# A change to a kernel

A Trainium2 kernel in raw Bass. Each change is traced through the code before it is run; then its result is given, and at the end why.

## The inputs

From the reference program:

~~~python
D_MODEL = 1024
BATCH = 1
SEQ = 1024
DEPTH = 2
GRID_W = 64
CTX_LEN = 256
N_EVEN = (DEPTH + 1) // 2
N_ODD = DEPTH // 2
EPS = 1e-6
ROPE_BASE = 10000.0
BLOCK = 128
F_GROUPS = 4
F_GROUP_DIM = 128
F_WIDTH = F_GROUPS * F_GROUP_DIM
MLA_HEADS = 8
MLA_NOPE = 64
MLA_ROPE = 32
MLA_V = 64
MLA_Q_RANK = 384
MLA_KV_RANK = 256
MLA_WIDTH = MLA_HEADS * MLA_V
MLA_SCALE = 1.0 / math.sqrt(MLA_NOPE + MLA_ROPE)
EVEN_SPLITS = (F_WIDTH, F_WIDTH, MLA_Q_RANK, MLA_KV_RANK, MLA_ROPE, MLA_WIDTH)
EVEN_IN = sum(EVEN_SPLITS)
KV_COL0 = 2 * F_WIDTH + MLA_Q_RANK
KV_COL1 = KV_COL0 + MLA_KV_RANK + MLA_ROPE
EVEN_OUT = F_WIDTH + MLA_WIDTH
GQA_HEADS = 16
GQA_KV_HEADS = 4
GQA_GROUP = GQA_HEADS // GQA_KV_HEADS
GQA_HEAD_DIM = 64
WINDOW = 128
GQA_Q = GQA_HEADS * GQA_HEAD_DIM
GQA_KV = GQA_KV_HEADS * GQA_HEAD_DIM
GQA_WIDTH = GQA_Q
GQA_SCALE = 1.0 / math.sqrt(GQA_HEAD_DIM)
ODD_SPLITS = (GQA_Q, GQA_KV, GQA_KV, GQA_WIDTH)
ODD_IN = sum(ODD_SPLITS)
N_EVEN_2 = (DEPTH + 1) // 2
def setup_inputs(seed=0):
    out = dict(first_inputs(seed))
    for name, value in second_inputs(seed + 1).items():
        if name != "x":
            out[name + "_2"] = value
    return out
def setup_inputs(seed=0):
    import zlib
    import numpy as np
    out = dict(_drawn_inputs(seed))
    spreads = {}
    factors = {'norm_g': 7.305,
     'e_q_norm': 8.0,
     'e_kv_norm': 8.0,
     'o_sink': 8.0,
     'lru_b_a_2': 64.0,
     'lru_b_x_2': 49.539}
    for name, (base, spread) in spreads.items():
        noise = np.random.default_rng([zlib.crc32(name.encode()), seed]).standard_normal(out[name].shape)
        drawn = base * np.exp(spread * noise) if base else spread * noise
        out[name] = __import__('jax').numpy.asarray(drawn.astype(out[name].dtype))
    for name, factor in factors.items():
        out[name] = (out[name] * factor).astype(out[name].dtype)
    return out
~~~

## The kernel

This version passes the check below. Parts that the changes do not touch are left out, as marked.

~~~python
from contextlib import ExitStack
import math
import numpy as np
import concourse.bass as bass
from concourse import mybir
F32 = mybir.dt.float32
F32R = mybir.dt.float32r
BF16 = mybir.dt.bfloat16
U32 = mybir.dt.uint32
ALU = mybir.AluOpType
ACT = mybir.ActivationFunctionType
AX_X = mybir.AxisListType.X
P = 128
D = 1024
KT = D // P
S = 1024
CTX = 256
NL, NCT = S // P, CTX // P
NT = NL + NCT
COLS = S + CTX
# ... lines 21 to 32 left out
HH = 4
LRU_AFTER = (2, 5, 8, 11)
# ... lines 35 to 40 left out
WS = 3
WSLOT = KT * 512
# ... lines 43 to 102 left out
        self.own, self.ins, self.sem = own, ins, None
    def then_inc(self, sem, n):
        self.ins.then_inc(sem, n)
        self.own.count[sem.name] = self.own.count.get(sem.name, 0) + n
        self.sem, self.at = sem, self.own.count[sem.name]
        return self
class InOrder:
    def __init__(self, eng, step):
        self.eng, self.step, self.last, self.count = eng, step, None, {}
# ... lines 112 to 120 left out
def build(nc, A, out):
    with ExitStack() as ctx:
        def sb(name, shape, dt=F32):
# ... lines 124 to 127 left out
        with ExitStack() as twins:
            HT_R, MIXT_R, W_R, WORK_R = [
# ... lines 130 to 132 left out
        HT = sb("HT", [P, KT * COLS])
        MIXT = sb("MIXT", [P, KT, COLS])
        W = sb("W", [P, WS, WSLOT])
        WORK = sb("WORK", [P, 18200])
# ... lines 137 to 149 left out
        HTv = HT[:, :].rearrange("p (k c) -> p k c", k=KT)
        def work(off, n):
            return WORK[:, off:off + n]
# ... lines 153 to 161 left out
        HTR = HT_R[:, :].rearrange("p (k c) -> p k c", k=KT)
# ... lines 163 to 169 left out
        w_in = [sem(f"w_in{i}") for i in range(WS)]
# ... lines 171 to 174 left out
        unit_ready = sem("unit_ready")
        ev = {"act": sem("act_evicted"), "dve": sem("dve_evicted")}
# ... lines 177 to 192 left out
        w_high = sem("w_high")
        w_low = sem("w_low")
        h_high = sem("h_high")
        h_low = sem("h_low")
# ... lines 197 to 201 left out
        logs_ready = sem("logs_ready")
        units, by_index, n_by = {}, [], {"act": 0, "dve": 0}
        ring = {"size": BANKS, "next": 0}
        last_in_bank = [None] * BANKS
        def bank_is_free(pe, bank):
            if last_in_bank[bank] is not None:
                by, n = last_in_bank[bank]
                pe.wait_ge(ev[by], n)
# ... lines 210 to 223 left out
        def view(eng, key):
            u, _, _, bank = units[key]
            eng.wait_ge(unit_ready, u + 1)
            return PS[:, bank * 512:(bank + 1) * 512]
        def take(eng, key, by):
            assert units[key][1] == by, (key, by)
            return view(eng, key)
        def pe_read(eng, key):
            eng.wait_ge(unit_ready, units[key][0] + 1)
        def landed(eng, *keys):
            for key in keys:
                _, b, n, _ = units[key]
                eng.wait_ge(ev[b], n)
        def rows_by_tile(w, c0, c1):
            return w.rearrange("(k p) n -> p k n", p=P)[:, :, c0:c1]
# ... lines 239 to 241 left out
        r_in, r_out = A["even_w_in_2"][0], A["even_w_out_2"][0]
        h_in, h_out = A["odd_w_in_2"][0], A["odd_w_out_2"][0]
        chunks = []
        def add(name, src):
            chunks.append((name, src))
# ... lines 247 to 258 left out
        for name, w in (("e_out", e_out),):
            for n in range(2):
                add(f"{name}{n}", rows_by_tile(w, 512 * n, 512 * n + 512))
        for name, c0 in (("g_gate0", 1536), ("g_gate1", 2048), ("g_kv", 1024), ("g_q0", 0), ("g_q1", 512)):
            add(name, rows_by_tile(o_in, c0, c0 + 512))
        for n in range(2):
            add(f"o_out{n}", rows_by_tile(o_out, 512 * n, 512 * n + 512))
        for name, c0 in (("r_gate", 1024), ("s_gate", 3072), ("r_qk", 0), ("r_v", 512), ("s_q", 1536),
                         ("s_k", 2048), ("s_v", 2560)):
            add(name, rows_by_tile(r_in, c0, c0 + 512))
# ... lines 269 to 276 stand in the diff
        def slot_view(n):
            _, src = chunks[n]
            k, w = src.shape[1], src.shape[2]
            return W[:, n % WS, 0:k * w].rearrange("p (k n) -> p k n", k=k)
        def weights(eng, name):
            n = chunk_at[name]
            loads = sum(src is not None for _, src in chunks[n % WS:n + 1:WS])
            eng.wait_ge(w_in[n % WS], 16 * loads)
            return slot_view(n)
        def by_k(ap):
            return ap.rearrange("p (k n) -> p k n", k=KT)
        out_chunks = [None, "e_out", "o_out", "r_out", "h_out"]
        w_hi = lambda n: by_k(WORK_R[:, 9728 + WSLOT * n:9728 + WSLOT * (n + 1)])
        r_hi = lambda n: by_k(WORK_R[:, 5888 + WSLOT * n:5888 + WSLOT * (n + 1)])
        split = {}
        for name in ("e_out", "o_out"):
            for n in range(2):
                split[f"{name}{n}"] = (w_hi(n), None)
        for name, n, was in (("r_gate", 0, None), ("s_gate", 1, None), ("r_qk", 0, "r_gate"), ("r_v", 1, "s_gate"),
                             ("s_q", 0, "r_qk"), ("s_k", 1, "r_v")):
# ... lines 297 to 316 stand in the diff
        split_at = {(b, i): n for n, (b, i) in enumerate(k for k in bounds if k[0])}
        TG = [(0, 256), (256, 768), (768, 1280)]
        TGL = TG[1:]
# ... lines 320 to 347 left out
        mla.P = [work(3840, 1280), work(5120, 1280)]
        mla.PT = [work(6400, 1280), work(15616, 1280)]
        mla.O = [work(16896, 512), work(17408, 512)]
        gqa.P = [work(11776, 640), work(12416, 640)]
        gqa.PT = [work(13056, 640), work(13696, 640)]
        gqa.O = [work(14336, 1024), work(15360, 1024)]
        stick.P = [HT[:, 2048:3072], HT[:, 3072:4096]]
# ... lines 355 to 393 left out
        SV = work(9984, 4096).rearrange("p (t n) -> p t n", t=NL)
# ... lines 395 to 401 stand in the diff
        XC = work(0, 4096).rearrange("p (k c) -> p k c", k=LT)
# ... lines 403 to 409 stand in the diff
        HDN, HQN = len(HD), len(HQK)
        HAT = [HT[:, 6144:6656], HT[:, 6656:7168]]
        HQI, HKD, HKN = HT[:, 7168:7680], HT[:, 7680:8192], HT[:, 8192:8704]
        HS = HT[:, 8704:9216].rearrange("p (h c) -> p h c", h=HH)
# ... lines 414 to 421 left out
        def _(pe):
# ... lines 423 to 428 left out
            def finish_unit(ins):
                ins.then_inc(unit_ready, 1)
            def project_t(key, w, f, c0, c1, by, k_rows=KT, src=None, m=P):
                bank = open_unit(pe, key, by)
                src = HTv if src is None else src
                for k in range(k_rows):
                    last = mm(bank[0:m, 0:c1 - c0], w[:, k, f:f + m], src[:, k, c0:c1], start=k == 0, stop=k == k_rows - 1)
                finish_unit(last)
                return last
            def project_n(key, t, w, f0, f1, by, k_rows=KT, src=None):
                bank = open_unit(pe, key, by)
                src = HTv if src is None else src
                for k in range(k_rows):
                    last = mm(bank[:, 0:f1 - f0], src[:, k, t * P:(t + 1) * P], w[:, k, f0:f1], start=k == 0, stop=k == k_rows - 1)
# ... lines 443 to 470 stand in the diff
                bank = open_unit(pe, key, by)
                for n, a in enumerate(ins_):
                    last = nc.tensor.transpose(bank[0:m, n * P:n * P + a.shape[0]], a, IDENT[0:a.shape[0], 0:a.shape[0]])
                finish_unit(last)
            def wait_h(b, c0, c1):
                for i in tiles_of(c0, c1):
                    landed(pe, ("xt", b, i, 0), ("xt", b, i, 1))
# ... lines 478 to 482 left out
            def modulation(l):
                if l == 0:
                    pe.wait_ge(silu_ready, 1)
                for m in range(7):
                    if m < 6:
# ... lines 488 to 493 left out
                        pe.sem_inc(unit_ready, 1)
# ... lines 495 to 515 left out
            def boundary(b, name):
# ... lines 517 to 521 left out
                for n, i in enumerate(tiles):
                    pe.wait_ge(mix_low, split_at[b, i] + 1)
                    for half in range(2):
                        bank = open_unit(pe, ("y", b, i, half), "dve" if b < 3 else "act")
                        c = slice(i * P, (i + 1) * P)
                        for k in range(KT):
                            if n == 0:
                                slab_split(f"{name}{half}", k)
                            high, low = HTR[:, k, c], MIXT_R[:, k, c]
# ... lines 531 to 534 left out
                        if i == tiles[-1]:
                            done_with(last, f"{name}{half}")
                            pe.wait_ge(w_used, used[0])
                            pe.sem_inc(unit_ready, 1)
# ... lines 539 to 545 left out
            def end_chunk(name):
                assert chunk_at[name] == used[0], name
                used[0] += 1
                pe.sem_inc(w_used, 1)
# ... lines 550 to 606 left out
            def gate(name):
# ... lines 608 to 613 left out
                pe.wait_ge(unit_ready, len(by_index))
# ... lines 615 to 621 left out
            pe.wait_ge(unit_ready, len(by_index))
# ... lines 623 to 653 left out
            pe.wait_ge(unit_ready, len(by_index))
# ... lines 655 to 669 left out
            pe.wait_ge(unit_ready, len(by_index))
# ... lines 671 to 685 left out
            pe.wait_ge(unit_ready, len(by_index))
            end_chunk("kvb")
            wqb = weights(pe, "qb")
            def mla_q(t):
                for half in range(2):
                    project_n(("qn", t, half), t, wqb, 384 * half, 384 * half + 384, "dve", k_rows=3, src=QAT)
                if t == NT - 1:
                    pe.wait_ge(unit_ready, len(by_index))
# ... lines 694 to 723 left out
            for n, name in enumerate(("g_gate0", "g_gate1")):
# ... lines 725 to 730 left out
                pe.wait_ge(unit_ready, len(by_index))
# ... lines 732 to 741 left out
            pe.wait_ge(unit_ready, len(by_index))
            end_chunk("g_kv")
            wq2 = [weights(pe, "g_q0"), weights(pe, "g_q1")]
            def gqa_q(t):
                for half in range(2):
                    project_n(("gq", t, half), t + NCT, wq2[half], 0, 512, "dve")
                if t == NL - 1:
                    pe.wait_ge(unit_ready, len(by_index))
# ... lines 750 to 787 left out
            pe.sem_inc(layer_done, 1)
            boundary(2, "o_out")
# ... lines 790 to 803 stand in the diff
                    bank = open_unit(pe, ("rs", u), "dve")
                    for h in range(RH):
                        last = mm(bank[:, h * P:(h + 1) * P], RKT[:, h // 2, :], RT[u % 2][:, h, :], start=True, stop=True)
                    finish_unit(last)
                if 2 <= t:
# ... lines 809 to 815 stand in the diff
                    u = t - 1
                    landed(pe, ("rs", u), ("rv", u))
# ... lines 818 to 834 left out
            pe.wait_ge(unit_ready, len(by_index))
            end_chunk("r_qk")
            end_chunk("r_v")
# ... lines 838 to 848 stand in the diff
            pe.sem_inc(layer_done, 1)
            def stick_scores(j, t, h, sc):
# ... lines 851 to 868 left out
            boundary(3, "r_out")
            def lru_gates(ct):
                pe.wait_ge(gw_in, 16 * 16)
                pe.wait_ge(dve_to_pe, 4 + ct)
                for gate in range(2):
# ... lines 874 to 896 stand in the diff
                    if t == 0:
                        pe.wait_ge(dve_to_pe, 8)
                    k, q = HK[:, t], HQ[:, t]
# ... lines 900 to 921 left out
            def hg_state(t):
                landed(pe, ("hkn", t))
                bank = open_unit(pe, ("hkv", t), "dve")
                for h in range(HH):
# ... lines 926 to 932 stand in the diff
                    hg_level(t, LEVELS)
# ... lines 934 to 942 left out
        def _(act):
# ... lines 944 to 948 left out
            def from_dve():
                got[0] += 1
                act.wait_ge(to_act, got[0])
            def give(ins):
                ins.then_inc(to_dve, 1)
# ... lines 954 to 968 left out
            for a, r, src in rows:
                act.dma_start(RAW[r:r + src.shape[0], a, :], src).then_inc(rows_in, 16)
            landed(act, "vc")
            f(SC[:, :, 0], VC[:, VA["c"]:VA["c"] + KT], ACT.Silu)
            f(SC[:, :, 1], VC[:, VA["c_ctx"]:VA["c_ctx"] + KT], ACT.Silu).then_inc(silu_ready, 1)
# ... lines 974 to 992 left out
            def y_rows(b, i):
                n = bound_at[b, i]
                for half in range(2):
                    bank = take(act, ("y", b, i, half), "act")
                    f(JUNK[:, 0:512], bank, ACT.Square, accum_out=SM[:, 4 + half:5 + half])
                    f(YB[n % 2][:, half * 512:(half + 1) * 512], bank, ACT.Copy).then_inc(ev["act"], 1)
                from_dve()
                give(f(SM[:, 7:8], SM[:, 6:7], ACT.Sqrt, scale=1.0 / D, bias=EPSC[:, :]))
            def split_high(name):
                high, was = split[name]
# ... lines 1003 to 1016 stand in the diff
                    c = slice(i * P, (i + 1) * P)
                    f(HTR[:, :, c], MIXT[:, :, c], ACT.Copy).then_inc(mix_high, 1)
                if b:
                    act.wait_ge(layer_done, closes[b])
                    high_parts(tiles[0])
                    for half in range(2):
                        split_high(f"{out_chunks[b]}{half}")
# ... lines 1024 to 1038 left out
            def silu_gate(name, kt0, groups):
                for c0, c1 in groups:
                    for q in range(4):
                        bank = take(act, (name, q, c0), "act")
                        f(MIXT[:, kt0 + q, c0:c1], bank[:, 0:c1 - c0], ACT.Silu).then_inc(ev["act"], 1)
            def copy_unit(key, dst, n, rows=P):
                bank = take(act, key, "act")
                f(dst, bank[0:rows, 0:n] if len(dst.shape) == 2 else bank[0:rows, 0:n].rearrange("p (h c) -> p h c", h=dst.shape[1]),
                  ACT.Copy).then_inc(ev["act"], 1)
# ... lines 1048 to 1082 left out
            for n, (tag, ka) in enumerate([("l", k) for k in range(NL)] + [("c", k) for k in range(NCT)]):
# ... lines 1084 to 1086 left out
                for gp in range(2):
                    bank = take(act, ("fp", tag, ka, gp), "act")
                    f(FP[n % 2][:, 2 * gp:2 * gp + 2, :, :].rearrange("p g r c -> p (g r c)"), bank, ACT.Copy).then_inc(ev["act"], 1)
            for n in range(NT + 1):
# ... lines 1091 to 1095 left out
                if n:
# ... lines 1097 to 1101 left out
                    f(KPT[64:96, c], bank[64:96, 256:384], ACT.Copy).then_inc(ev["act"], 1)
# ... lines 1103 to 1113 left out
            silu_gate("g_gate0", 0, TGL)
            silu_gate("g_gate1", 4, TGL)
            act.wait_ge(stream_out, 2)
            for n in range(NT):
                copy_unit(("gkt", n), KT2[:, :, n * P:(n + 1) * P], 512)
            def gqa_qt(t):
                for half in range(2):
                    copy_unit(("gqt", t, half), QT2[t % 2][:, 4 * half:4 * half + 4, :], 512)
# ... lines 1122 to 1132 stand in the diff
            silu_gate("s_gate", 4, TGL)
            split_high("r_v")
            def head_rms(key, junk):
                bank = view(act, key)
# ... lines 1137 to 1139 left out
                give(f(SM[:, 36:40], SM[:, 32:36], ACT.Sqrt, scale=1.0 / P, bias=EPSC[:, :]))
# ... lines 1141 to 1153 left out
            for name, dst, scale in (("s_q", SQT, S_SCALE), ("s_k", SKT, 1.0)):
                split_high("s_k" if name == "s_q" else "s_v")
                for c0, c1 in TGL:
                    for q in (1, 3):
                        bank = take(act, (name, q, c0), "act")
                        f(dst[:, q, c0 - CTX:c1 - CTX], bank, ACT.Copy, scale=scale).then_inc(ev["act"], 1)
# ... lines 1160 to 1162 left out
            def stick_a(j):
# ... lines 1164 to 1170 left out
                give(f(a, a, ACT.Ln, bias=1.0))
            def stick_b(j):
                n = n_keys(stick, stick.jobs[j][0])
                act.wait_ge(s_free, j + 1)
                f(stick.P[j % 2][:, 0:n], SR[j % 2][:, 0:n], ACT.Exp).then_inc(p_ready, 1)
# ... lines 1176 to 1185 stand in the diff
            f(SM[:, 44:48], SM[:, 44:48], ACT.Ln, bias=1.0)
            give(f(SM[:, 60:64], SM[:, 56:60], ACT.Exp))
            from_dve()
            give(f(SM[:, 72:76], SM[:, 68:72], ACT.Ln))
            def lru_gates(ct):
                if ct >= 2:
                    act.wait_ge(lru_done, ct - 1)
                for gate in range(2):
                    b0 = VB["b_a" if gate == 0 else "b_x"] + ct
                    for half in range(2):
                        bank = take(act, ("lg", ct, gate, half), "act")
                        dst = LR[ct % 2][:, half * 512:half * 512 + 512] if gate == 0 else LX[:, ct, half * 512:half * 512 + 512]
                        f(dst, bank, ACT.Sigmoid, bias=VC[:, b0:b0 + 1]).then_inc(ev["act"], 1)
# ... lines 1199 to 1228 stand in the diff
                    f(HA, HA, ACT.Exp)
                    give(f(HL_, HA, ACT.Ln, bias=1.0))
                if r == 2:
                    from_dve()
                    give(f(HK[:, :, h, :], HTT, ACT.Exp, bias=SM[:, 72 + h:73 + h]))
# ... lines 1234 to 1258 left out
        def _(dve):
# ... lines 1260 to 1276 left out
            def give(ins):
                ins.then_inc(to_act, 1)
# ... lines 1279 to 1306 left out
            def gate_rows(l, j):
                for n in range(2):
# ... lines 1309 to 1311 left out
                    ins.then_inc(diag_ready, 1)
                    bank = take(dve, ("gb", l, j, n), "dve")
# ... lines 1314 to 1327 stand in the diff
                link(v.reciprocal(SM[:, 84:85], SM[:, 2 + n % 2:3 + n % 2]))
                if n >= 2:
                    pb, pi = bounds[n - 2]
                    if pb < 4:
                        pe_read(dve, ("xt", pb, pi, 1))
# ... lines 1333 to 1345 left out
            def boundary(b):
# ... lines 1347 to 1353 left out
                def low_parts(i):
                    c = slice(i * P, (i + 1) * P)
                    dve.wait_ge(mix_high, split_at[b, i] + 1)
                    v.tensor_tensor(MIXT_R[:, :, c], MIXT[:, :, c], HTR[:, :, c], ALU.subtract).then_inc(mix_low, 1)
# ... lines 1358 to 1362 left out
                for k, i in enumerate(tiles):
# ... lines 1364 to 1368 left out
                    if b in (1, 2):
# ... lines 1370 to 1375 left out
                        ins = v.tensor_tensor(x, x, YB[n % 2], ALU.add)
# ... lines 1377 to 1381 left out
                    elif b > 2:
# ... lines 1383 to 1388 left out
                        ins = v.tensor_tensor(x, x, YB[n % 2], ALU.add)
# ... lines 1390 to 1400 left out
            def copy_unit(key, dst, n, rows=P):
                bank = take(dve, key, "dve")
                v.tensor_copy(dst, bank[0:rows, 0:n]).then_inc(ev["dve"], 1)
# ... lines 1404 to 1569 left out
            def gqa_q(t):
                for half in range(2):
                    bank = take(dve, ("gq", t, half), "dve")
                    if half == 0 and t:
                        pe_read(dve, ("gqt", t - 1, 1))
                    rope(heads4(QN2[:, half * 512:(half + 1) * 512], 8), heads4(bank, 8), C2[:, t], S2[:, t],
                         heads4(TMP2[:, half * 512:(half + 1) * 512], 8), 8, GD).then_inc(ev["dve"], 1)
            gqa_q(0)
            attention(gqa, None, row_max(gqa, G_SCALE), True,
# ... lines 1579 to 1587 stand in the diff
            dve.wait_ge(tab_in, 48)
            dve.wait_ge(stream_out, 3)
# ... lines 1590 to 1593 left out
            def head_norm(key, dst):
# ... lines 1595 to 1623 left out
            for name, dst, scale in (("s_q", SQT, S_SCALE), ("s_k", SKT, 1.0)):
                split_low("s_k" if name == "s_q" else "s_v")
                for c0, c1 in TGL:
                    for q in (0, 2):
                        bank = take(dve, (name, q, c0), "dve")
                        v.tensor_scalar(dst[:, q, c0 - CTX:c1 - CTX], bank, scale, None, ALU.mult).then_inc(ev["dve"], 1)
# ... lines 1630 to 1632 left out
            def stick_b(j):
# ... lines 1634 to 1639 left out
                link(v.tensor_tensor_scan(r[:, ::-1], sp[:, ::-1], sp[:, ::-1], 0.0, ALU.add, ALU.max))
                v.tensor_tensor(r, z, r, ALU.subtract).then_inc(s_free, 1)
# ... lines 1642 to 1655 stand in the diff
            v.scalar_tensor_tensor(SM[:, 40:44], lam, 0.0, SM[:, 44:48], ALU.min, ALU.subtract)
            v.tensor_scalar(SM[:, 48:52], SM[:, 40:44], LRU_C, None, ALU.mult)
            v.tensor_scalar(SM[:, 52:56], SM[:, 40:44], -LRU_C, None, ALU.mult)
            v.reciprocal(SM[:, 56:60], SM[:, 60:64])
            v.tensor_tensor(SM[:, 60:64], SM[:, 60:64], SM[:, 56:60], ALU.mult)
# ... lines 1661 to 1666 stand in the diff
            for ct in range(LT):
                cw = [VC[:, VB["conv_w"] + 4 * q + ct:VB["conv_w"] + 4 * q + ct + 1] for q in range(CONV)]
                cb = VC[:, VB["conv_b"] + ct:VB["conv_b"] + ct + 1]
                v.tensor_scalar(XC[:, ct, :], LX[:, ct, 0:S], cw[0], cb, ALU.mult, ALU.add)
                for q in range(1, CONV):
                    ins = v.scalar_tensor_tensor(XC[:, ct, :], LX[:, ct, q:q + S], cw[q], XC[:, ct, :], ALU.mult, ALU.add)
                tell_pe(ins)
            for ct in range(LT):
# ... lines 1675 to 1678 left out
                give(v.scalar_tensor_tensor(LM, LM, 1.0, LTH, ALU.add, ALU.mult))
                v.tensor_tensor(ig, ig, x, ALU.mult)
                from_act()
                v.memset(LM[:, 0:1], 1.0)
                v.tensor_tensor(ig, ig, LM, ALU.mult)
                v.tensor_tensor_scan(x, a, ig, 0.0, ALU.mult, ALU.add)
                m = MIXT[:, 4 + ct, CTX:]
# ... lines 1686 to 1706 stand in the diff
                    give(v.scalar_tensor_tensor(HA, x, -1.0, x, ALU.mult, ALU.min))
                if r == 2:
                    from_act()
                    v.scalar_tensor_tensor(HA, x, 0.0, HL_, ALU.min, ALU.subtract)
                    give(v.tensor_tensor(HTT, HA, x, ALU.subtract))
                    v.tensor_scalar(HA, HA, SM[:, 72 + h:73 + h], None, ALU.add)
# ... lines 1713 to 1719 stand in the diff
            tell_pe(v.memset(HS, 0.0))
            dve.wait_ge(tab_in, 64)
            for g, (c0, c1) in enumerate(TGL):
                for q in range(4):
                    landed(dve, ("h_q", q, c0))
# ... lines 1725 to 1752 left out
            def new_state(t):
                bank = take(dve, ("hkv", t), "dve")
                for h in range(HH):
                    ins = v.scalar_tensor_tensor(HS[:, h, :], HS[:, h, :], SM[:, 76 + h:77 + h], bank[:, h * P:(h + 1) * P],
# ... lines 1757 to 1778 left out
        def _(pool):
# ... lines 1780 to 1811 left out
            def log_decays():
                order = InOrder(pool, pool_step)
                sub, copy = order.op(nc.gpsimd.tensor_tensor), order.op(nc.gpsimd.tensor_copy)
                pool.wait_ge(logs_ready, 1)
# ... lines 1816 to 1866 left out
        def _(sp):
            sp.wait_ge(const_in, 48)
            sp.wait_ge(rows_in, 16 * 13)
            for n, (name, src) in enumerate(chunks):
                if src is None:
                    continue
                if n >= WS:
                    sp.wait_ge(w_used, n - WS + 1)
                sp.dma_start(slot_view(n), src).then_inc(w_in[n % WS], 16)
# ... lines 1876 to 1895 left out
~~~

## The check

Each version is built for the chip and then run in the instruction-level simulator with its race detector on. The run must end, and the outputs must be finite and agree with the reference within bounds. A version can fail by a data race, a semaphore race, a deadlock, NaN or inf, wrong values, a read of memory that it has not written, or a refusal by the build. The simulator fills memory that was never written with NaN and refuses most reads of bytes that still belong to an earlier tile. The race detector takes semaphore waits and drains, with what follows from them, as order. Queue order serves between TensorE's matmuls and transposes, except in the row-tile case below; on another engine it does not order a compute instruction's write after an earlier compute instruction's read, whatever the distance. It also counts as data races, when nothing orders them, two engines on one PSUM bank and 32-partition quadrant, reads included; two matmuls from different row tiles of one tiling mode into one bank and quadrant; and two Pool instructions in which different Q7 cores both read or both write the same 16 partitions, the cores being counted from each operand's start partition. A wait on an engine's compute instruction covers its earlier compute instructions. Most reads of SBUF or PSUM bytes last written under another tensor's name are refused, padding included.

## Change 1, to the kernel above

~~~diff
--- before.py
+++ after.py
@@ -269,8 +269,11 @@
         add("s_v_high", None)
         for n in range(2):
             add(f"r_out{n}", rows_by_tile(r_out, 512 * n, 512 * n + 512))
-        for name, c0 in (("l_x", 2048), ("l_gate", 2560), ("h_gate", 1536), ("h_f", 512), ("h_q", 0), ("h_i", 1024)):
-            add(name, rows_by_tile(h_in, c0, c0 + 512))
+        for name, c0 in (("l_x", 2048), ("l_gate", 2560), ("h_gate", 1536), ("h_f", 512), ("h_i", 1024), ("h_q", 0)):
+            for n in range(2):
+                add(f"{name}{n}", rows_by_tile(h_in, c0 + 256 * n, c0 + 256 * n + 256))
+            if name in ("h_f", "h_q", "h_i"):
+                add(f"{name}_held", None)
         for n in range(2):
             add(f"h_out{n}", rows_by_tile(h_out, 512 * n, 512 * n + 512))
         chunk_at = {name: n for n, (name, _) in enumerate(chunks)}
@@ -297,20 +300,35 @@
             split[name] = (r_hi(n), was)
         split["s_v"] = (by_k(W_R[:, chunk_at["s_v_high"] % WS, :]), "s_q")
         assert chunk_at["s_v_high"] - WS == chunk_at["s_q"]
-        for name in ("r_out", "h_out"):
-            for n in range(2):
-                split[f"{name}{n}"] = (w_hi(n), None)
-        split_order = {name: n for n, name in enumerate(split)}
+        for n in range(2):
+            split[f"r_out{n}"] = (w_hi(n), None)
+        half_chunks = [f"{name}{n}" for name in ("l_x", "l_gate", "h_gate", "h_f", "h_i", "h_q") for n in range(2)]
+        half = lambda name, n: by_k(W_R[:, chunk_at[name] % WS, 2048 * n:2048 * (n + 1)])
+        for name in half_chunks:
+            split[name] = (half(name, 1), None)
+        for n in range(2):
+            split[f"h_out{n}"] = (w_hi(n), None)
+        held = chunk_at["h_f_held"] % WS
+        assert held == chunk_at["h_q_held"] % WS == chunk_at["h_i_held"] % WS
+        assert chunk_at["h_f_held"] - WS == chunk_at["h_gate1"]
+        slab_step = {name: 4 if name in half_chunks else 1 for name in split}
+        slabs_before, slabs = {}, 0
+        for name in split:
+            slabs_before[name] = slabs
+            slabs += KT // slab_step[name]
         def high_of(name):
             return split[name][0]
         def low_of(name):
-            return by_k(W_R[:, chunk_at[name] % WS, :])
-        def h_part(g, k, t=None):
+            return half(name, 0) if name in half_chunks else by_k(W_R[:, chunk_at[name] % WS, :])
+        second_high = {2: 14080, 3: 4096}
+        def h_part(b, g, k, t=None):
             if g == 0:
                 a = (MIXT_R if k < 4 else HTR)[:, 2 * (k % 4):2 * (k % 4) + 2, 0:CTX]
                 return a if t is None else a[:, t // 2, (t % 2) * P:(t % 2 + 1) * P]
-            a = WORK_R[:, 14080 + 512 * k:14080 + 512 * (k + 1)]
+            o = second_high[b] + 512 * k
+            a = WORK_R[:, o:o + 512]
             return a.rearrange("p (a c) -> p a c", a=2) if t is None else a[:, t * P:(t + 1) * P]
+        h_done = {2: 0, 3: 2 * KT}
         bounds = [(b, i) for b in range(5) for i in (range(NT) if b < 2 else range(NCT, NT))]
         bound_at = {k: n for n, k in enumerate(bounds)}
         closes = {1: 1, 2: 2, 3: 4, 4: 6}
@@ -395,7 +413,7 @@
         SA = [HT[:, 0:1024], HT[:, 1024:2048]]
         SR, SSP = [HT[:, 6144:7168], HT[:, 9216:10240]], HT[:, 7168:8192]
         HQ = work(0, 4096).rearrange("p (t h c) -> p t h c", t=NL, h=HH)
-        HB = work(4096, 4096).rearrange("p (t h c) -> p t h c", t=NL, h=HH)
+        HB = W[:, held, :].rearrange("p (t h c) -> p t h c", t=NL, h=HH)
         HV = work(8192, 4096).rearrange("p (t n) -> p t n", t=NL)
         LXW = S + CONV - 1
         LX = work(12288, LT * LXW).rearrange("p (k c) -> p k c", k=LT)
@@ -403,7 +421,7 @@
         LR = [work(8192, 1024), work(9216, 1024)]
         LTH, LM = work(10240, 1024), work(11264, 1024)
         HK = work(12288, 4096).rearrange("p (t h c) -> p t h c", t=NL, h=HH)
-        HA, HTT = MIXT[:, :, 0:P], MIXT[:, :, P:2 * P]
+        HA, HTT = [work(1024 * n, 1024).rearrange("p (t c) -> p t c", t=NL) for n in range(2)]
         HL_ = work(16400, 1024).rearrange("p (t c) -> p t c", t=NL)
         HD = [HT[:, 512 * n:512 * n + 512] for n in range(4)] + [work(16400 + 512 * n, 512) for n in range(3)]
         HQK = [HT[:, 2048 + 1024 * n:3072 + 1024 * n].rearrange("p (r c) -> p r c", r=2) for n in range(4)]
@@ -443,28 +461,29 @@
                 finish_unit(last)
                 return last
             def slab_split(name, k):
-                pe.wait_ge(w_low, KT * split_order[name] + k + 1)
+                pe.wait_ge(w_low, slabs_before[name] + k // slab_step[name] + 1)
             def three_passes(out, a, b_, k):
                 mm(out, a[0], b_[0], start=k == 0, stop=False)
                 mm(out, a[1], b_[0], start=False, stop=False)
                 return mm(out, a[0], b_[1], start=False, stop=k == KT - 1)
-            def split_t(key, name, f, g, by):
+            def split_t(b, key, name, f, g, by):
                 bank = open_unit(pe, key, by)
                 c0, c1 = TGL[g]
                 for k in range(KT):
                     slab_split(name, k)
-                    pe.wait_ge(h_low, KT * g + k + 1)
+                    pe.wait_ge(h_low, h_done[b] + KT * g + k + 1)
                     fs = slice(f * P, (f + 1) * P)
                     last = three_passes(bank.rearrange("p (a c) -> p a c", a=2), (high_of(name)[:, k, fs], low_of(name)[:, k, fs]),
-                                        (h_part(g, k), HTR[:, k, c0:c1].rearrange("p (a c) -> p a c", a=2)), k)
+                                        (h_part(b, g, k), HTR[:, k, c0:c1].rearrange("p (a c) -> p a c", a=2)), k)
                 finish_unit(last)
-            def split_n(key, t, name, by):
+            def split_n(b, key, t, name, by):
                 bank = open_unit(pe, key, by)
+                width = high_of(name).shape[2]
                 for k in range(KT):
                     slab_split(name, k)
-                    pe.wait_ge(h_low, KT * (t // 4) + k + 1)
+                    pe.wait_ge(h_low, h_done[b] + KT * (t // 4) + k + 1)
                     c = CTX + t * P
-                    last = three_passes(bank, (h_part(t // 4, k, t % 4), HTR[:, k, c:c + P]),
+                    last = three_passes(bank[:, 0:width], (h_part(b, t // 4, k, t % 4), HTR[:, k, c:c + P]),
                                         (high_of(name)[:, k, :], low_of(name)[:, k, :]), k)
                 finish_unit(last)
             def transposes(key, ins_, by, m=P):
@@ -790,14 +809,14 @@
             for name in ("r_gate", "s_gate"):
                 for g, (c0, _) in enumerate(TGL):
                     for f in range(4):
-                        split_t((name, f, c0), name, f, g, "act")
+                        split_t(2, (name, f, c0), name, f, g, "act")
                 pe.wait_ge(unit_ready, len(by_index))
                 end_chunk(name)
             def head_pairs_out(tag, t, buf):
                 transposes(("rot", tag, t), [buf[:, k * P:(k + 1) * P] for k in range(4)], "dve")
             for t in range(NL + 2):
                 if t < NL:
-                    split_n(("rqk", t), t, "r_qk", "dve")
+                    split_n(2, ("rqk", t), t, "r_qk", "dve")
                 if 1 <= t <= NL:
                     u = t - 1
                     landed(pe, ("rt", u))
@@ -809,7 +828,7 @@
                     landed(pe, ("ro", t - 2))
                     head_pairs_out("r", t - 2, ON)
                 if t < NL:
-                    split_n(("rv", t), t, "r_v", "act")
+                    split_n(2, ("rv", t), t, "r_v", "act")
                     landed(pe, ("rqk", t))
                     transposes(("rt", t), [RN[t % 2][:, k * P:(k + 1) * P] for k in range(4)], "act")
                 if 1 <= t <= NL:
@@ -838,11 +857,11 @@
             for name in ("s_q", "s_k"):
                 for g, (c0, _) in enumerate(TGL):
                     for f in range(4):
-                        split_t((name, f, c0), name, f, g, "act" if f % 2 else "dve")
+                        split_t(2, (name, f, c0), name, f, g, "act" if f % 2 else "dve")
                 pe.wait_ge(unit_ready, len(by_index))
                 end_chunk(name)
             for t in range(NL):
-                split_n(("sv", t), t, "s_v", "act" if t % 2 else "dve")
+                split_n(2, ("sv", t), t, "s_v", "act" if t % 2 else "dve")
             pe.wait_ge(unit_ready, len(by_index))
             end_chunk("s_v")
             end_chunk("s_v_high")
@@ -874,23 +893,27 @@
                     for half in range(2):
                         bank = open_unit(pe, ("lg", ct, gate, half), "act")
                         finish_unit(mm(bank, GW[:, 4 * gate + ct, :], XC[:, ct, half * 512:half * 512 + 512], start=True, stop=True))
-            for n, name in enumerate(("l_x", "l_gate", "h_gate", "h_f", "h_q")):
-                w = weights(pe, name)
-                for g, (c0, c1) in enumerate(TGL):
-                    if n == 0:
-                        wait_h(3, c0, c1)
-                    for f in range(4):
-                        project_t((name, f, c0), w, f * P, c0, c1, "act" if n in (1, 2) or f % 2 else "dve")
-                        u = 8 * (n - 1) + 4 * g + f
-                        if u in LRU_AFTER:
-                            lru_gates(LRU_AFTER.index(u))
-                pe.wait_ge(unit_ready, len(by_index))
-                end_chunk(name)
-            w = weights(pe, "h_i")
-            for t in range(NL):
-                project_n(("hv", t), t + NCT, w, 0, 512, "act" if t % 2 else "dve")
-            pe.wait_ge(unit_ready, len(by_index))
-            end_chunk("h_i")
+            def h_tiles(half_n):
+                for t in range(NL):
+                    split_n(3, ("hv", t, half_n), t, f"h_i{half_n}", "act" if t % 2 else "dve")
+            for n, name in enumerate(("l_x", "l_gate", "h_gate", "h_f", "h_i", "h_q")):
+                for half_n in range(2):
+                    if name == "h_i":
+                        h_tiles(half_n)
+                        pe.wait_ge(unit_ready, len(by_index))
+                        end_chunk(f"{name}{half_n}")
+                        continue
+                    for g, (c0, c1) in enumerate(TGL):
+                        for r in range(2):
+                            f = 2 * half_n + r
+                            split_t(3, (name, f, c0), f"{name}{half_n}", r, g, "act" if n in (1, 2) or f % 2 else "dve")
+                            u = 8 * (n - 1) + 4 * half_n + 2 * g + r
+                            if u in LRU_AFTER:
+                                lru_gates(LRU_AFTER.index(u))
+                    pe.wait_ge(unit_ready, len(by_index))
+                    end_chunk(f"{name}{half_n}")
+                if n >= 3:
+                    end_chunk(f"{name}_held")
             pe.sem_inc(layer_done, 1)
             def hg_level(t, m):
                 if m == LEVELS:
@@ -926,7 +949,7 @@
                     last = mm(bank[:, h * P:(h + 1) * P], HKN[:, h * P:(h + 1) * P], HV[:, t, h * P:(h + 1) * P], start=True, stop=True)
                 finish_unit(last)
             for t in range(NL):
-                landed(pe, ("hv", t))
+                landed(pe, ("hv", t, 0), ("hv", t, 1))
             for t in range(NL + 1):
                 after = {1: hg_out, 2: hg_state, 3: lambda t: (landed(pe, ("ho", t)), head_pairs_out("h", t, HON))}
                 if t < NL:
@@ -1003,14 +1026,15 @@
                 if was is not None:
                     act.wait_ge(w_used, chunk_at[was] + 1)
                 w = weights(act, name)
-                for k in range(KT):
-                    f(high[:, k, :], w[:, k, :], ACT.Copy).then_inc(w_high, 1)
-            def h_split_high(g):
+                m = slab_step[name]
+                for k in range(0, KT, m):
+                    f(high[:, k:k + m, :], w[:, k:k + m, :], ACT.Copy).then_inc(w_high, 1)
+            def h_split_high(b, g):
                 for i in tiles_of(*TGL[g]):
-                    landed(act, ("xt", 2, i, 0), ("xt", 2, i, 1))
+                    landed(act, ("xt", b, i, 0), ("xt", b, i, 1))
                 for k in range(KT):
                     c0, c1 = TGL[g]
-                    f(h_part(g, k), HTv[:, k, c0:c1].rearrange("p (a c) -> p a c", a=2), ACT.Copy).then_inc(h_high, 1)
+                    f(h_part(b, g, k), HTv[:, k, c0:c1].rearrange("p (a c) -> p a c", a=2), ACT.Copy).then_inc(h_high, 1)
             def boundary(b):
                 tiles = [i for bb, i in bounds if bb == b]
                 def high_parts(i):
@@ -1122,11 +1146,11 @@
             gqa_qt(0)
             attention(gqa, None, softmax(gqa, G_SCALE), lambda t, h: gqa_qt(t + 1) if t + 1 < NL and h == 8 else None)
             boundary(2)
-            h_split_high(0)
+            h_split_high(2, 0)
             act.wait_ge(stream_out, 3)
             pe_read(act, ("xt", 2, NT - 1, 1))
             split_high("r_gate")
-            h_split_high(1)
+            h_split_high(2, 1)
             split_high("s_gate")
             silu_gate("r_gate", 0, TGL)
             split_high("r_qk")
@@ -1176,10 +1200,15 @@
             nc.scalar.preload_act_table_set(EXP_AND_LN)
             attention(stick, stick_a, stick_b, lambda t, h: None)
             boundary(3)
+            h_split_high(3, 0)
             act.wait_ge(stream_out, 4)
-            for c0, c1 in TGL:
-                for q in (1, 3):
-                    copy_unit(("l_x", q, c0), LX[:, q, c0 - CTX + 3:c1 - CTX + 3], 512)
+            pe_read(act, ("xt", 3, NT - 1, 1))
+            split_high("l_x0")
+            h_split_high(3, 1)
+            for half_n in range(2):
+                split_high(half_chunks[half_n + 1])
+                for c0, c1 in TGL:
+                    copy_unit(("l_x", 2 * half_n + 1, c0), LX[:, 2 * half_n + 1, c0 - CTX + 3:c1 - CTX + 3], 512)
             from_dve()
             nc.scalar.preload_act_table_set(EXP_AND_LN)
             f(SM[:, 44:48], SM[:, 40:44], ACT.Exp)
@@ -1199,30 +1228,43 @@
                 f(LTH, LR[ct % 2], ACT.Tanh, scale=SM[:, 52 + ct:53 + ct])
                 give(f(LR[ct % 2], LR[ct % 2], ACT.Exp, scale=SM[:, 48 + ct:49 + ct]))
             for n, name in enumerate(("l_gate", "h_gate")):
-                for g, (c0, c1) in enumerate(TGL):
-                    for q in range(4):
-                        u = 8 * n + 4 * g + q
-                        bank = take(act, (name, q, c0), "act")
-                        f(MIXT[:, 4 - 4 * n + q, c0:c1], bank[:, 0:c1 - c0], ACT.Silu).then_inc(ev["act"], 1)
-                        if u in LRU_AFTER:
-                            lru_gates(LRU_AFTER.index(u))
-                        if u - 1 in LRU_AFTER:
-                            from_dve()
-                            give(f(LM, LM, ACT.Sqrt))
+                for half_n in range(2):
+                    split_high(half_chunks[2 * n + half_n + 3])
+                    for g, (c0, c1) in enumerate(TGL):
+                        for r in range(2):
+                            q = 2 * half_n + r
+                            u = 8 * n + 4 * half_n + 2 * g + r
+                            bank = take(act, (name, q, c0), "act")
+                            f(MIXT[:, 4 - 4 * n + q, c0:c1], bank[:, 0:c1 - c0], ACT.Silu).then_inc(ev["act"], 1)
+                            if u in LRU_AFTER:
+                                lru_gates(LRU_AFTER.index(u))
+                            if u - 1 in LRU_AFTER:
+                                from_dve()
+                                give(f(LM, LM, ACT.Sqrt))
             def by_tiles(name, dst, q, g, c0):
                 bank = take(act, (name, q, c0), "act")
                 f(dst[:, 4 * g:4 * g + 4, q, :], bank.rearrange("p (t c) -> p t c", t=4), ACT.Copy).then_inc(ev["act"], 1)
-            for g, (c0, c1) in enumerate(TGL):
-                for q in (1, 3):
-                    by_tiles("h_f", HB, q, g, c0)
+            for half_n in range(2):
+                split_high(half_chunks[half_n + 7])
+                for g, (c0, c1) in enumerate(TGL):
+                    by_tiles("h_f", HB, 2 * half_n + 1, g, c0)
             act.wait_ge(lru_done, LT)
+            split_high("h_i1")
             nc.scalar.preload_act_table_set(EXP_AND_LN)
-            for u in range(2 * NL):
+            for u in range(3 * NL):
+                if u == 12:
+                    split_high("h_q0")
+                if u == 2 * NL:
+                    split_high("h_q1")
+                    act.wait_ge(logs_ready, 1)
                 if u % 2:
-                    if u < NL:
-                        by_tiles("h_q", HQ, u % 4, u // 4, TGL[u // 4][0])
+                    if u < 2 * NL:
+                        copy_unit(("hv", u % NL, u // NL), HV[:, u % NL, 256 * (u // NL):256 * (u // NL) + 256], 256)
                     else:
-                        copy_unit(("hv", u - NL), HV[:, u - NL, :], 512)
+                        g, q = (u // 2) % 2, 2 * ((u - 2 * NL) // 4) + 1
+                        by_tiles("h_q", HQ, q, g, TGL[g][0])
+                if u >= 4 * HH:
+                    continue
                 h, r = divmod(u, 4)
                 if r == 0:
                     from_dve()
@@ -1314,14 +1356,16 @@
                     v.tensor_copy(GB[j][:, n * 512:(n + 1) * 512], bank).then_inc(ev["dve"], 1)
             def split_low(name):
                 w = weights(dve, name)
+                m = slab_step[name]
+                for n in range(KT // m):
+                    ks = slice(m * n, m * n + m)
+                    dve.wait_ge(w_high, slabs_before[name] + n + 1)
+                    v.tensor_tensor(low_of(name)[:, ks, :], w[:, ks, :], high_of(name)[:, ks, :], ALU.subtract).then_inc(w_low, 1)
+            def h_split_low(b, g):
                 for k in range(KT):
-                    dve.wait_ge(w_high, KT * split_order[name] + k + 1)
-                    v.tensor_tensor(low_of(name)[:, k, :], w[:, k, :], high_of(name)[:, k, :], ALU.subtract).then_inc(w_low, 1)
-            def h_split_low(g):
-                for k in range(KT):
-                    dve.wait_ge(h_high, KT * g + k + 1)
+                    dve.wait_ge(h_high, h_done[b] + KT * g + k + 1)
                     halves = lambda ap: ap[:, k, TGL[g][0]:TGL[g][1]].rearrange("p (a c) -> p a c", a=2)
-                    v.tensor_tensor(halves(HTR), halves(HTv), h_part(g, k), ALU.subtract).then_inc(h_low, 1)
+                    v.tensor_tensor(halves(HTR), halves(HTv), h_part(b, g, k), ALU.subtract).then_inc(h_low, 1)
             def norm_rows(b, i):
                 n = bound_at[b, i]
                 from_act()
@@ -1579,9 +1623,9 @@
                       lambda t, h: gqa_q(t + 1) if t + 1 < NL and h == 2 else None, 0, CTX)
             dve.wait_ge(layer_done, 2)
             boundary(2)
-            h_split_low(0)
+            h_split_low(2, 0)
             split_low("r_gate")
-            h_split_low(1)
+            h_split_low(2, 1)
             split_low("s_gate")
             split_low("r_qk")
             split_low("r_v")
@@ -1642,14 +1686,18 @@
             attention(stick, stick_b, None, False, lambda t, h: None, 4, CTX)
             dve.wait_ge(layer_done, 4)
             boundary(3)
+            h_split_low(3, 0)
+            split_low("l_x0")
+            h_split_low(3, 1)
             dve.wait_ge(stream_out, 4)
             lam = VC[:, VB["lam"]:VB["lam"] + 4]
             lbl = VC[:, VB["lb"]:VB["lb"] + 4]
             for ct in range(LT):
                 v.memset(LX[:, ct, 0:CONV - 1], 0.0)
-            for c0, c1 in TGL:
-                for q in (0, 2):
-                    copy_unit(("l_x", q, c0), LX[:, q, c0 - CTX + 3:c1 - CTX + 3], 512)
+            for half_n in range(2):
+                split_low(half_chunks[half_n + 1])
+                for c0, c1 in TGL:
+                    copy_unit(("l_x", 2 * half_n, c0), LX[:, 2 * half_n, c0 - CTX + 3:c1 - CTX + 3], 512)
             v.scalar_tensor_tensor(SM[:, 40:44], lam, -1.0, lam, ALU.mult, ALU.min)
             give(v.tensor_tensor(SM[:, 56:60], lbl, lbl, ALU.subtract))
             from_act()
@@ -1661,6 +1709,7 @@
             v.tensor_tensor(SM[:, 60:64], SM[:, 60:64], SM[:, 60:64], ALU.subtract)
             give(v.tensor_scalar(SM[:, 68:72], SM[:, 60:64], -1.0, 1.0, ALU.mult, ALU.add))
             from_act()
+            split_low("l_gate1")
             for c0, c1 in TGL:
                 for q in range(4):
                     landed(dve, ("l_x", q, c0))
@@ -1686,21 +1735,30 @@
                 for c0, _ in TGL:
                     landed(dve, ("l_gate", ct, c0))
                 v.tensor_tensor(m, m, x, ALU.mult).then_inc(lru_done, 1)
+                split_low(half_chunks[ct + 4])
             def by_tiles(name, dst, q, g, c0):
                 bank = take(dve, (name, q, c0), "dve")
                 v.tensor_copy(dst[:, 4 * g:4 * g + 4, q, :], bank.rearrange("p (t c) -> p t c", t=4)).then_inc(ev["dve"], 1)
-            for g, (c0, c1) in enumerate(TGL):
-                for q in (0, 2):
-                    by_tiles("h_f", HB, q, g, c0)
+            for half_n in range(2):
+                for g, (c0, c1) in enumerate(TGL):
+                    by_tiles("h_f", HB, 2 * half_n, g, c0)
+                split_low(f"h_i{half_n}")
             for c0, c1 in TGL:
                 for q in range(4):
                     landed(dve, ("h_f", q, c0))
-            for u in range(2 * NL):
+            for u in range(3 * NL):
+                if u == 12:
+                    split_low("h_q0")
+                if u == 2 * NL:
+                    split_low("h_q1")
                 if u % 2 == 0:
-                    if u < NL:
-                        by_tiles("h_q", HQ, u % 4, u // 4, TGL[u // 4][0])
+                    if u < 2 * NL:
+                        copy_unit(("hv", u % NL, u // NL), HV[:, u % NL, 256 * (u // NL):256 * (u // NL) + 256], 256)
                     else:
-                        copy_unit(("hv", u - NL), HV[:, u - NL, :], 512)
+                        g, q = (u // 2) % 2, 2 * ((u - 2 * NL) // 4)
+                        by_tiles("h_q", HQ, q, g, TGL[g][0])
+                if u >= 4 * HH:
+                    continue
                 h, r = divmod(u, 4)
                 x = HB[:, :, h, :]
                 if r == 0:
@@ -1713,7 +1771,8 @@
                     for t in range(NL):
                         ins = v.tensor_tensor_scan(HB[:, t, h, :], HA[:, t, :], HA[:, t, :], 0.0, ALU.add, ALU.min)
                     from_act()
-            ins.then_inc(logs_ready, 1)
+                    if h == HH - 1:
+                        ins.then_inc(logs_ready, 1)
             dve.wait_ge(layer_done, 5)
             for buf in HAT + HQK:
                 v.memset(buf, 0.0)
~~~

### Trace

1. Hunks in order.
 - Chunk list: l_x…h_q become 256-column halves, h_i goes before h_q, and `_held` chunks with no source are added.
 - Split tables: `half`, `slab_step`, `slabs_before`, `second_high`, `h_done`.
 - HB moves to the W slot `held`. HA and HTT move from MIXT to WORK 0..2048.
 - PE: `split_t` and `split_n` take b, and layer 3 projects in three passes with `("hv", t, half_n)` units.
 - ACT: `split_high` in slabs of 4, `h_split_high(3, …)`, reordered gate loops, a u loop of 24.
 - DVE: the matching low parts, and `logs_ready` moved to h == 3.

2. Slots. Call l_x0 chunk a. Then l_x1 a+1, l_gate a+2 and a+3, h_gate a+4 and a+5, h_f a+6 and a+7, held a+8, h_i a+9 and a+10, held a+11, h_q a+12 and a+13, held a+14, h_out a+15 and a+16. With WS = 3, the held chunks a+8, a+11, a+14 share the slot of a+5 (h_gate1), as the asserts require. h_out0 and h_out1 use the two other slots, so no DMA touches HB. `end_chunk` meets its assert in this order, because the held ends follow the second halves of h_f, h_i, h_q.

3. Slot bytes. WSLOT is 4096. A half is 8·256 = 2048, so the DMA and the low part use 0..2048 and `half(name, 1)` uses 2048..4096. Does ACT write the high half before the slot is free? It first calls `weights`, whose DMA waited `w_used, n - WS + 1`, and PE increments that after `pe.wait_ge(unit_ready, len(by_index))`, or, for r_out0 and r_out1, by `done_with` on their last matmul. For l_x0 the wait is a−2, so s_v_high is over. `loads` skips None sources, so `w_in` stays right.

4. HB over h_gate1. Its first writer evicts an h_f0 unit. PE issues those units after waiting for h_gate1's units, so the old weights are read out. HB covers all 4096 under the name W and is read as W after `landed(dve, ("h_f", q, c0))`. No twin-name read remains.

5. Split counts. `slabs_before` follows dict insertion: r_out, the twelve halves (2 slabs each), h_out. ACT order: l_x0, indices 1, 2, then 3, 4, 5, 6 in the gate loop, 7, 8 in the h_f loop, h_i1, h_q0, h_q1. DVE order: l_x0, 1, 2, l_gate1, then `half_chunks[ct + 4]` = 4, 5, 6, 7, then h_i0, h_i1, h_q0, h_q1. The same order on both, so each `w_high` and `w_low` value means one slab. PE's `k // 4 + 1` asks for slab 1 at k = 0..3 and 2 at k = 4..7.

6. The h parts. `h_done[3]` = 16, matching two groups of KT in layer 2. Group 0 goes to columns 0:256 of MIXT and HT. Boundary tiles start at column 256 and `layer_done` 4 has closed the stick work. Group 1 goes to WORK 4096..8192, after ACT's `pe_read(act, ("xt", 3, NT - 1, 1))` and `stream_out`. XC is 0..4096, LR starts at 8192, LX at 12288, and r_out's highs at 9728, so none of these overlaps. HB, formerly at 4096, and HA/HTT, formerly at MIXT 0:256, were both moved out.
 PE waits `h_low`, whose DVE writer waited `h_high`, whose ACT writer waited for the transposes to land. That replaces the removed `wait_h`.

7. Can the gate phase deadlock? ACT's l_x1 and l_gate0 loads need only r_out0 and r_out1 finished. DVE does l_gate1 before the conv; ACT's matching high is after its Ln give and needs only l_x0 finished, so it comes.
 In l_gate0, u = 0..3, and lru_gates(0) follows u = 2 on both PE and ACT. ct = 0 needs `("l_gate", 0, c0)` for both groups, which are u = 0 and 2. DVE then waits for h_gate0's high, which ACT makes at the start of half 1.
 In the middle, lru_gates(2) at u = 8 waits `lru_done` 1. ACT made h_gate1's high before that, so DVE passes ct = 1.
 At the end, u = 11 is the last unit of h_gate0. lru_gates(3) waits `lru_done` 2, which ct = 1 gives. ACT then makes h_f0's high before u = 12, which DVE's wait after ct = 2 needs, and only then does ACT wait for the LM of ct = 3. No cycle.

8. The h_f/h_i phase. ACT makes h_f1, evicts h_f0's odd units, makes h_i0, then evicts h_f1's odd units. DVE takes the even units in the same order, with h_i0 and h_i1 after. ACT's `lru_done, LT` is met by ct = 3 before DVE waits for h_f1. h_i1's load needs h_f1 over, which needs only h_f1's lows and banks. This closes.

9. The u loop. u = 0..7 copies `("hv", u, 0)`, 8..15 `("hv", u-8, 1)`, odd on ACT and even on DVE, as PE assigns. At u = 12, h_q0 needs h_i0 finished, which it is once its units ran; ACT makes the high before its `from_dve` of r = 0, so DVE's low is not starved. At u = 16, h_q1 needs h_i1 finished, whose units were all evicted.
 DVE u = 16, 18, 20, 22 gives (q, g) = (0,0), (0,1), (2,0), (2,1); ACT 17..23 gives q = 1, 1, 3, 3. PE produces exactly these. Both engines `continue` from u = 16, so the give and from counts are unchanged.

10. HQ overlays HA and HTT at WORK 0..2048. Does ACT write HQ at u = 17 while DVE scans HA? ACT first does `act.wait_ge(logs_ready, 1)`, which sits on the last scan at h = 3. Does DVE at u = 16 overwrite HTT under ACT's last Exp? DVE's `from_act()` after the scans follows that give. DVE's own scan-then-write order rests on the InOrder helper, whose body is left out. XC is dead by HA's first write, as the `lg` units have landed and DVE itself did the last product. HV over LR and LM follows `lru_done` on ACT and the InOrder helper on DVE.

11. Pool. `log_decays` waits `logs_ready` 1, which may now come while PE still projects h_q from HT, MIXT 0:256 and WORK 4096..8192. Its writes are left out. In the passing version hv(7) was likewise not ordered before that increment, and it read HT columns inside HD[2], so any HD[2] write there needed another wait. Whether it writes elsewhere among the newly read bytes is not shown.

12. Operands. In layer 3 `bank[:, 0:width]` is 256 columns, one bank. Stationary tiles are 128×128. ACT and DVE read PSUM and write SBUF; Pool gets no PSUM. The Trainium skill's rule of one bank per matmul output holds. The first pass of k = 0 starts the group and the rest accumulate.

13. Weighing: no printed line fails. The riskiest new access is the HQ write over HA, closed by `act.wait_ge(logs_ready, 1)`; the residue is Pool's unseen use of bytes PE now reads later. The forecast is a pass.

Verdict before the run: it passes the check (chance of passing: 75 in 100).

### Result

The version failed with a data race.

~~~text
RaceCondition: Single-core race (core 0)
READ(WORK) without proper synchronization with prior op WRITE(WORK) which is Activation instruction #1777, but this READ is only synchronized with Activation instructions through #1776.
Prior Instruction I-21699 : ACT Activation wait:S[w_high]>=128 out=[dt.float32@WORK_set+128:[[18200, 128], [512, 4], [1, 128]]] in=[dt.float32@PS_set+512:[[4096, 128], [1, 512]], 0, 1, 0] func=ActivationFunctionType.Copy  update:S[act_evicted]++1
Current Instruction I-15595 :  PE Matmult out=[dt.float32@PS_set+128:[[4096, 128], [1, 128]]] in=[dt.float32@WORK_set+128:[[18200, 128], [1, 128]], dt.float32@WORK_set+12416:[[18200, 128], [1, 128]]] start_tensor_calc=True stop_tensor_calc=True tile_size=(128, 128) tile_position=(0, 0) 
~~~

## Trying a fix

The prior write is ACT instruction #1777, I-21699, filling WORK+128 with strides 512 and 1: `HQ[:, 0:4, 1, :]`, the u = 17 eviction of `("h_q", 1, 256)`. The current PE read I-15595 takes WORK+128 and WORK+12416, which are `HQ[:, 0, 1]` and `HK[:, 0, 1]`. PE is ordered only through #1776. Its printed waits there are `landed` on the hv units and `dve_to_pe` 8. Formerly ACT copied every h_q unit before hv, so waiting for hv covered them. The change copies hv at u below 16 and h_q afterwards, while DVE's `tell_pe(v.memset(HS, 0.0))` precedes its own h_q waits. PE therefore has to wait for h_q itself. Beside the hv waits, one loop over both groups and all four q covers every HQ head, the DVE-written ones included.

~~~diff
--- before.py
+++ after.py
@@ -951,4 +951,6 @@
             for t in range(NL):
                 landed(pe, ("hv", t, 0), ("hv", t, 1))
+            for c0, _ in TGL:
+                landed(pe, *[("h_q", q, c0) for q in range(4)])
             for t in range(NL + 1):
                 after = {1: hg_out, 2: hg_state, 3: lambda t: (landed(pe, ("ho", t)), head_pairs_out("h", t, HON))}
~~~

The waits name the very evictions that fill HQ, and they precede every hg matmul, so #1777 and its later siblings are ordered. They add no increment and change no count. No cycle follows: all h_q units are already issued, and ACT's `logs_ready` comes from DVE scans that need nothing later from PE. The remaining risk is a second fault in left-out Pool, ACT or DVE code that relied on the old h_q-before-hv order. Chance of passing: 75 in 100.

The patched version passed the check.

The run confirms that ordering PE's reads after the h_q copies ends the race; it was not run on a chip. The patch cures it and keeps the new order. Its waits on q = 0 and 2 likely add nothing, as DVE's own copies precede its HS tell. "Formerly ACT copied every h_q unit before hv" is wrong: under `if u % 2:` ACT copied only the units of odd q, and DVE copied the even ones.

## Why change 1 failed

The rule is the check's: a wait on an engine's compute instruction covers its earlier compute instructions and no later one. Before the change, PE's `landed(pe, ("hv", t))` also carried the odd h_q copies, because ACT issued them first. `pe.wait_ge(dve_to_pe, 8)` matches the HS memset, since the conv tells are 4 to 7; of the HQ copies it covers DVE's even ones alone. The Trainium skill makes engines independent, joined only by semaphores, so a chip could read stale HQ (not run).

The trace in hindsight. Step 9 matched the h_q copies to their producers, and step 10 asked which earlier uses of WORK 0..2048 the HQ writes could disturb. Neither visited HQ's reader, `k, q = HK[:, t], HQ[:, t]` on PE.

Step 1 recorded that h_i now goes before h_q, but the trace never asked which waits that order had carried. The printed hunk `landed(pe, ("hv", t, 0), ("hv", t, 1))`, set beside the new ACT loop, was enough to find the gap.

Step 13's "no printed line fails" is false: the printed waits on PE leave its read of HQ unordered. `act.wait_ge(logs_ready, 1)` orders HQ's write after the old HA use; it says nothing about the read that follows, for which the patched version adds waits on PE. The slot and slab counts of steps 2 and 5 hold on recount.

To carry over. When a change swaps the order in which an engine evicts two results, find each result's reader on another engine and check that it waits on the one now written later, or on something ordered after that write. A wait on the other result covered it only while that result came last.
